# A change to a kernel

A Trainium2 kernel in raw Bass. Each change is traced through the code before it is run; then its result is given, and at the end why.

## The inputs

From the reference program:

~~~python
D_MODEL = 1024
BATCH = 1
SEQ = 256
DEPTH = 2
N_EVEN = (DEPTH + 1) // 2
N_ODD = DEPTH // 2
NORM_EPS = 1e-6
HEAD_DIM = 64
ROPE_DIM = HEAD_DIM // 4
ROPE_THETA = 500000.0
MASK_NEG = -1e30
RWKV_HEADS = 8
RWKV_WIDTH = RWKV_HEADS * HEAD_DIM
RWKV_DECAY_RANK = 32
RWKV_A_RANK = 32
RWKV_GATE_RANK = 96
RWKV_GN_EPS = 64e-5
RWKV_COLS = 3 * RWKV_WIDTH + RWKV_DECAY_RANK + RWKV_A_RANK + RWKV_GATE_RANK
RWKV_SPLITS = [RWKV_WIDTH, 2 * RWKV_WIDTH, 3 * RWKV_WIDTH, 3 * RWKV_WIDTH + RWKV_DECAY_RANK, 3 * RWKV_WIDTH + RWKV_DECAY_RANK + RWKV_A_RANK]
NSA_Q_HEADS = 8
NSA_KV_HEADS = 2
NSA_GROUP = NSA_Q_HEADS // NSA_KV_HEADS
NSA_WIDTH = NSA_Q_HEADS * HEAD_DIM
NSA_KV_WIDTH = NSA_KV_HEADS * HEAD_DIM
NSA_COLS = NSA_WIDTH + 6 * NSA_KV_WIDTH + 3 * NSA_Q_HEADS
NSA_SPLITS = [NSA_WIDTH + i * NSA_KV_WIDTH for i in range(7)]
CMP_BLOCK = 32
CMP_STRIDE = 16
CMP_HIDDEN = 2 * HEAD_DIM
SLC_BLOCK = 64
SLC_TOPN = 16
SLC_Q_CHUNK = 64
WINDOW = 512
WIN_BLOCK = 128
~~~

The reference program's inputs, by name, type and shape:

~~~text
x: float32 [1, 256, 1024]
norm_mix: float32 [2, 1024]
norm_ffn: float32 [2, 1024]
norm_final: float32 [1024]
hyb_w_in: float32 [1, 1024, 3000]
hyb_w_out: float32 [1, 1024, 1024]
rwkv_mu: float32 [1, 1696]
rwkv_w0: float32 [1, 512]
rwkv_w_up: float32 [1, 32, 512]
rwkv_a0: float32 [1, 512]
rwkv_a_up: float32 [1, 32, 512]
rwkv_g_up: float32 [1, 96, 512]
rwkv_k_k: float32 [1, 512]
rwkv_k_a: float32 [1, 512]
rwkv_r_k: float32 [1, 8, 64]
rwkv_gn_w: float32 [1, 512]
rwkv_gn_b: float32 [1, 512]
nsa_pe_k: float32 [1, 32, 64]
nsa_w1_k: float32 [1, 2048, 128]
nsa_b1_k: float32 [1, 128]
nsa_w2_k: float32 [1, 128, 64]
nsa_pe_v: float32 [1, 32, 64]
nsa_w1_v: float32 [1, 2048, 128]
nsa_b1_v: float32 [1, 128]
nsa_w2_v: float32 [1, 128, 64]
ssm_w_in: float32 [1, 1024, 5152]
ssm_conv_w: float32 [1, 4, 3072]
ssm_conv_b: float32 [1, 3072]
ssm_dt_bias: float32 [1, 32]
ssm_a_log: float32 [1, 32]
ssm_d: float32 [1, 32]
ssm_norm_w: float32 [1, 2048]
ssm_w_out: float32 [1, 2048, 1024]
moe_wg: float32 [2, 1024, 4]
moe_bg: float32 [2, 4]
moe_we: float32 [2, 1024, 32]
moe_be: float32 [2, 32]
moe_w_gate: float32 [2, 32, 1024, 512]
moe_w_up: float32 [2, 32, 1024, 512]
moe_w_down: float32 [2, 32, 512, 1024]
~~~

## The kernel

This version passes the check below. Parts that the changes do not touch are left out, as marked.

~~~python
import math
import numpy as np
import concourse.bass as bass
from concourse import mybir
from contextlib import ExitStack
F32 = mybir.dt.float32
F32R = mybir.dt.float32r
U32 = mybir.dt.uint32
I32 = mybir.dt.int32
ALU = mybir.AluOpType
ACT = mybir.ActivationFunctionType
AX = mybir.AxisListType
P = 128
D = 1024
SEQ = 256
HALVES = SEQ // P
# ... lines 17 to 19 left out
HEADS, HD = 8, 64
RW = HEADS * HD
W_RANK, A_RANK, G_RANK = 32, 32, 96
# ... lines 23 to 40 left out
CAP, CAP_S = 64, 32
# ... lines 42 to 52 left out
    at, out = 0, {}
# ... lines 54 to 57 left out
CHK = 64
# ... lines 59 to 73 left out
def shape_tables():
    c = np.zeros((P, NCONST), np.float32)
    def put(name, v):
        at, n = CONST[name]
# ... lines 78 to 99 left out
    tok = i[:, None] + P * np.arange(HALVES)[None, :]
# ... lines 101 to 112 left out
    put("levT", np.tile(lev[:CHK].transpose(2, 1, 0), (2, 1, 1)))
# ... lines 114 to 117 left out
    def one(self, mark=None):
        self.n += 1
        if mark is not None:
            assert mark not in self.new, mark
            self.new[mark] = (self.key, self.n)
        return 1
def build(nc, a, known, new):
# ... lines 125 to 128 left out
    pe_done, act_done, dve_done, pool_done = sem("pe_done"), sem("act_done"), sem("dve_done"), sem("pool_done")
    sems = {"pe": pe_done, "act": act_done, "dve": dve_done, "pool": pool_done}
    E = {k: Count(k, new) for k in sems}
    PE, AC, DV, PO = E["pe"], E["act"], E["dve"], E["pool"]
    def at(*mark):
        who, n = known.get(mark, ("pe", 1))
        return sems[who], n
# ... lines 136 to 156 left out
    def take(pe, *job, pool=tuple(range(8))):
        n = turn["n"].get(pool, 0)
        turn["n"][pool] = n + 1
        b = pool[n % len(pool)]
        if turn["last"][b] is not None:
            pe.wait_ge(*at("read", *turn["last"][b]))
        turn["last"][b] = job
        new[("bank",) + job] = ("pe", b)
        return bank[b]
    def bank_of(*job):
        return bank[known.get(("bank",) + job, ("pe", 0))[1]]
    def rep(ap, n, axis=1):
        ap = ap.unsqueeze(axis)
        shape = list(ap.shape)
        shape[axis] = n
        return ap.to_broadcast(shape)
# ... lines 173 to 206 left out
    def inverse(dve, tag, t, std, rstd):
        dve.wait_ge(*at("std", tag, t))
        nc.vector.reciprocal(rstd[:, t:t + 1], std[:, t:t + 1]).then_inc(dve_done, DV.one(("rstd", tag, t)))
# ... lines 210 to 248 left out
    def load(eng, name, dst, src):
        loads[name] += 16
        eng.dma_start(dst, src).then_inc(s_ld[name], 16)
# ... lines 252 to 361 left out
    zlo, lo3 = hyb("zlo", [P, 2, SEQ + 1]), hyb("lo3", [P, 2, SEQ])
# ... lines 363 to 383 left out
    cmx = hyb("cmx", [P, 2 * HEADS])
# ... lines 385 to 396 left out
    cum, exc, dd = R4("cum"), R4("exc"), R4("dd")
    scl = hyb("scl", [P, 4, NCHK])
    hyb_carried = hyb.slots()
    kp = R4("kp")
# ... lines 401 to 417 left out
    ar = front[:, 0:2 * D].rearrange("p (c x s) -> p c x s", c=4, x=2)
# ... lines 419 to 421 left out
    SL = HALVES * HEADS
    wr = [b[:, :].rearrange("p (k n) -> p k n", k=KD) for b in (even, odd)]
    akr, wu = (even[:, 2 * D * i:2 * D * (i + 1)].rearrange("p (n x s) -> p n x s", n=SL, x=2) for i in range(2))
    xr_ = odd[:, 0:2 * D].rearrange("p (n x s) -> p n x s", n=SL, x=2)
    lv = odd[:, 2 * D:4 * D].rearrange("p (b n s) -> p b n s", b=2, n=SL)
    nrb = flat(z[:, :, :], "c", "t")[:, 0:3 * D].rearrange("p (n x s) -> p n x s", n=SL, x=3)
    qkf = flat(qk[:, :, :, :], "t", "n", "d")
    bh, kh = (qkf[:, D * i:D * (i + 1)].rearrange("p (c t) -> p c t", c=4) for i in range(2))
    kk2, rk = exc, dcy
    slots64 = lambda x: flat(x[:, :, :], "c", "t").rearrange("p (n s) -> p n s", n=SL)
    tri, triT, prod = slots64(amt), slots64(kk), slots64(kp)
# ... lines 433 to 435 left out
    S = dd[:, :, :].rearrange("p j (c s) -> p j c s", c=4)
    gsq = prod.rearrange("p (t n) i -> p t n i", t=HALVES)
    r4, k4, v4 = zz[:, 0:4, :], zz[:, 4:8, :], zz[:, 8:12, :]
    g_up = par[0:G_RANK, RW:2 * RW]
# ... lines 440 to 451 left out
    NR, NK, NV = 0, 1, 2
# ... lines 453 to 456 left out
    slot = lambda t, e, c: t * HEADS + e * 4 + c
    at64 = lambda q: slice(CHK * q, CHK * q + CHK)
    head = lambda e, c: slice((2 * c + e) * HD, (2 * c + e + 1) * HD)
    chunk = lambda t, q: slice(t * P + CHK * q, t * P + CHK * (q + 1))
    tok = lambda t: slice(t * P, (t + 1) * P)
    @block.sync
    def _(sp):
# ... lines 464 to 494 left out
        sp.wait_ge(*at("gup", 1))
# ... lines 496 to 518 left out
    def _(dve):
        V = nc.vector
        def go(ins, *mark):
            ins.then_inc(dve_done, DV.one(mark or None))
        def did(ins, *mark):
            go(ins, *mark)
            dve.wait_ge(dve_done, DV.n)
        def shifted(g, j):
            dve.wait_ge(*at("read", "feat", g, j))
            c0 = 4 * g + 2 * j
            did(V.tensor_tensor(zz[:, c0:c0 + 2, :], z[:, c0:c0 + 2, 0:SEQ], z[:, c0:c0 + 2, 1:SEQ + 1],
                                ALU.subtract))
            for c in (c0, c0 + 1):
                go(V.scalar_tensor_tensor(out=zz[:, c, :], in0=zz[:, c, :], scalar=FT("mu")[:, c:c + 1],
                                          in1=z[:, c, 1:SEQ + 1], op0=ALU.mult, op1=ALU.add), "zz", c)
        def shifted_lo(i, n, mu):
            dve.wait_ge(*at("read", "lo", i))
            did(V.tensor_tensor(lo3[0:n, i, :], zlo[0:n, i, 0:SEQ], zlo[0:n, i, 1:SEQ + 1], ALU.subtract))
            go(V.scalar_tensor_tensor(out=lo3[0:n, i, :], in0=lo3[0:n, i, :], scalar=FT(mu, n),
                                      in1=zlo[0:n, i, 1:SEQ + 1], op0=ALU.mult, op1=ALU.add), "zlo", i)
        def rope(x, cos, sin, t4, *mark):
# ... lines 540 to 544 left out
            go(V.tensor_tensor(x2, t4[2], t4[3], ALU.add), *mark)
        def scores(i):
            t, br, g = UNITS[i]
            w = P * (t + 1)
            if i >= 2:
                dve.wait_ge(*at("ptT", i - 2, UNITS[i - 2][0]))
            mask = C("causal")[:, P:2 * P] if t == 0 else C("causal")
            for e in range(2):
                dve.wait_ge(*at("s", i, e))
                go(V.scalar_tensor_tensor(out=pr[:, i % 2, 2 * e:2 * e + 2, 0:w],
                                          in0=bank_of("s", i, e)[:, 0:2 * w].rearrange("p (m k) -> p m k", m=2),
                                          scalar=SCALE, in1=rep(mask, 2), op0=ALU.mult, op1=ALU.add),
                   "read", "s", i, e)
            dve.wait_ge(dve_done, DV.n)
            go(V.tensor_reduce(nmx[:, i, :], pr[:, i % 2, :, 0:w], AX.X, ALU.max, negate=True), "nmx", i)
        gv = gts[:, :, :].rearrange("p t (n b) -> p t n b", b=3)
        def weighted(i):
            t, br, g = UNITS[i]
            w = P * (t + 1)
            dve.wait_ge(*at("exp", i))
            did(V.reciprocal(den[:, i, :], den[:, i, :]))
            did(V.tensor_tensor(den[:, i, :].rearrange("p (e m) -> p e m", e=2),
                                den[:, i, :].rearrange("p (e m) -> p e m", e=2),
                                gv[:, t, g * GQ:(g + 1) * GQ, br + 1].rearrange("p (m e) -> p e m", e=2), ALU.mult))
            go(V.tensor_tensor(pr[:, i % 2, :, 0:w], pr[:, i % 2, :, 0:w], rep(den[:, i, :], w, 2), ALU.mult),
               "weighted", i)
# ... lines 571 to 588 left out
        for t in range(HALVES):
            for q in range(KD // 4):
                dve.wait_ge(*at("turn", "mix0", t, q))
                go(V.tensor_tensor(uT[:, 4 * q:4 * q + 4, tok(t)],
# ... lines 593 to 602 left out
        trig = [rep(C(n).rearrange("p (t d) -> p t d", t=HALVES), 2 * HEADS, 2) for n in ("cos", "sin")]
# ... lines 604 to 607 left out
        for g in range(KV):
            for half in range(2):
                go(V.tensor_tensor(blk[:, 16 * half:16 * half + 16, g * NCMP:(g + 1) * NCMP],
                                   cT[:, g, 16 * half:16 * half + 16 * NCMP].rearrange("d (n b) -> d b n", b=16),
                                   rep(pe_[:, 16 * half:16 * half + 16], NCMP, 2), ALU.add), "blk", g, half)
        shifted_lo(0, W_RANK + A_RANK, "mu_wa")
        shifted_lo(1, G_RANK, "mu_g")
        shifted(NK, 0)
# ... lines 616 to 618 left out
        shifted(NK, 1)
# ... lines 620 to 629 left out
        for c in range(4):
            dve.wait_ge(*at("dcy", c))
            go(V.tensor_tensor_scan(cum[:, c, :], C("scankeep"), dcy[:, c, :], 0.0, ALU.mult, ALU.add))
        dve.wait_ge(dve_done, DV.n)
        dve.wait_ge(*at("ksum"))
        go(V.tensor_scalar(rn[:, :], bank_of("ksum")[0:HEADS, 0:SEQ], 1e-24, None, ALU.max), "read", "ksum")
        go(V.tensor_tensor(exc[:, :, :], cum[:, :, :], dcy[:, :, :], ALU.subtract), "logs")
# ... lines 637 to 640 left out
            dve.wait_ge(*at("amt", c))
        did(V.scalar_tensor_tensor(out=kp[:, :, :], in0=amt[:, :, :], scalar=-1.0, in1=rep(FT("k_a"), SEQ, 2),
                                   op0=ALU.add, op1=ALU.mult))
        go(V.scalar_tensor_tensor(out=kp[:, :, :], in0=kp[:, :, :], scalar=1.0, in1=k4, op0=ALU.add,
                                  op1=ALU.mult))
        dve.wait_ge(*at("ksqrt"))
        go(V.reciprocal(rn[:, :], rn[:, :]), "rn")
        shifted(NR, 0)
        scores(0)
        for e in range(2):
            dve.wait_ge(*at("sc", e))
            for t in range(HALVES):
                go(V.scalar_tensor_tensor(out=pc[:, e, t], in0=bank_of("sc", e)[
                    :, 4 * NCMP * t:4 * NCMP * (t + 1)].rearrange("p (m c) -> p m c", m=4), scalar=SCALE,
                    in1=rep(cpen[:, t, :], 4), op0=ALU.mult, op1=ALU.add), *(("read", "sc", e) if t else ()))
        dve.wait_ge(dve_done, DV.n)
# ... lines 657 to 663 stand in the diff
                               bank_of("rnb", j)[:, :].rearrange("p (c t) -> p c t", c=2), ALU.mult),
               "read", "rnb", j)
        dve.wait_ge(dve_done, DV.n)
        did(V.tensor_tensor(bh, kk[:, :, :], amt[:, :, :], ALU.mult))
        dve.wait_ge(*at("exps"))
# ... lines 669 to 685 stand in the diff
        for e in range(2):
            dve.wait_ge(*at("nn", e))
            go(V.tensor_tensor(split(tri)[:, :, e],
                               bank_of("nn", e)[:, :].rearrange("p (t c s) -> p t c s", t=HALVES, c=4),
# ... lines 690 to 719 stand in the diff
                    continue
                for g in range(2):
                    dve.wait_ge(*at(name, l, g))
                    sl = dst[:, HEADS * g:HEADS * g + HEADS, :]
                    go(V.tensor_tensor(sl, bank_of(name, l, g)[:, :].rearrange("p (c s) -> p c s", s=CHK), sl,
                                       ALU.add), "read", name, l, g)
            dve.wait_ge(dve_done, DV.n)
        weighted(1)
        scores(2)
        compressed_turned(0)
        grown(1)
        weighted(2)
        scores(3)
        grown(2)
        weighted(3)
        scores(4)
        compressed_turned(1)
        grown(3)
        weighted(4)
        scores(5)
        grown(4)
        weighted(5)
        scores(6)
        grown(5)
        weighted(6)
        scores(7)
        for t in range(HALVES):
            dve.wait_ge(*at("wu", t, 1))
            go(V.tensor_copy(wu[:, slot(t, 1, 0):slot(t, 1, 4), :, :],
                             bank_of("wu", t, 1)[:, :].rearrange("p (c x s) -> p c x s", c=4, x=2)),
               "read", "wu", t, 1)
        weighted(7)
# ... lines 752 to 755 left out
        def maps(j):
            dve.wait_ge(*at("qm", j))
            both = bank_of("qm", j)[:, :].rearrange("p (c x s) -> p c x s", c=4, x=2)
            if j < NCHK - 1:
                go(V.tensor_tensor(mt[:, j - 1], both[:, :, 1, :], rep(C("ident64"), 4), ALU.add), "mt", j)
            go(V.tensor_tensor(qt[:, j], both[:, :, 0, :], ar[:, :, 1, CHK * j:CHK * (j + 1)], ALU.add), "qt", j)
            new[("read", "qm", j)] = ("dve", DV.n)
        def carried(j):
            dve.wait_ge(*at("read", "g", j))
            dve.wait_ge(*at("ms", j))
            did(V.tensor_tensor(gs[:, j - 1], bank_of("ms", j)[:, 0:256].rearrange("p (c i) -> p c i", c=4),
                                gs[:, j - 1], ALU.add), "read", "ms", j)
            did(V.tensor_tensor(S[:, j + 1], gs[:, j - 1], rep(scl[:, :, j], HD, 2), ALU.mult), "S", j + 1)
# ... lines 769 to 775 left out
        for t in range(HALVES):
            rows = slice(0, P) if t else slice(CHK, P)
            dve.wait_ge(*at("read", "y", t))
            for e in range(2):
                dve.wait_ge(*at("qs", t, e))
                go(V.tensor_tensor(byhead(mixr[rows, t, :])[:, e], byhead(mixr[rows, t, :])[:, e],
                                   bank_of("qs", t, e)[rows, 0:256].rearrange("p (c i) -> p c i", c=4),
                                   ALU.add), "read", "qs", t, e)
            dve.wait_ge(dve_done, DV.n)
            did(V.tensor_reduce(st8[:, t, :], Y[:, t], AX.X, ALU.add))
# ... lines 786 to 788 left out
            did(V.tensor_reduce(st8[:, t, :], gsq[:, t], AX.X, ALU.add), "gnsum", t)
        dve.wait_ge(*at("gain"))
        for t in range(HALVES):
            dve.wait_ge(*at("gnsqrt", t))
            did(V.reciprocal(st8[:, t, :], st8[:, t, :]))
            did(V.tensor_tensor(Y[:, t], Y[:, t], rep(st8[:, t, :], HD, 2), ALU.mult))
            did(V.tensor_tensor(mixr[:, t, :], mixr[:, t, :], gate[:, t, :], ALU.mult))
            did(V.tensor_tensor(mixr[:, t, :], mixr[:, t, :], pre[:, t, :], ALU.add), "mixr", t)
    @block.gpsimd
    def _(pool):
        G = nc.gpsimd
        def go(ins, *mark):
            ins.then_inc(pool_done, PO.one(mark or None))
        pool.wait_ge(*at("read", "rb"))
        for q in range(KD // 4):
            go(G.tensor_tensor(uTs[:, 4 * q:4 * q + 4, :], uT[:, 4 * q:4 * q + 4, :], rep(rb, 4), ALU.mult), "uTs", q)
        pcs = pc[:, :, :, :, :].rearrange("p e t m c -> p (e t m) c")
        ok = C("cmpok").rearrange("p (t n) -> p t n", t=HALVES)
        cgate = cmx[:, :].rearrange("p (e t m) -> p e t m", e=2, t=HALVES)
        gv = gts[:, :, :].rearrange("p t (n b) -> p t n b", b=3)
        pool.wait_ge(*at("cshare"))
        pool.wait_ge(*at("gates"))
        for e in range(2):
            go(G.tensor_tensor(cgate[:, e], cgate[:, e],
                               gv[:, :, :, 0].rearrange("p t (m e) -> p e t m", e=2)[:, e], ALU.mult))
        pool.wait_ge(pool_done, PO.n)
        go(G.tensor_tensor(pcs, pcs, rep(cmx[:, :], NCMP, 2), ALU.mult))
        pool.wait_ge(pool_done, PO.n)
        for e in range(2):
# ... lines 818 to 829 stand in the diff
        go(G.tensor_tensor(heads_(pre), heads_(vt), rep(bon[:, :, :].rearrange("p t n -> p (t n)"), HD, 2), ALU.mult))
        masked(2)
        pool.wait_ge(*got("par"))
        pool.wait_ge(pool_done, PO.n)
        go(G.tensor_tensor(pre, pre, rep(gn_b, HALVES), ALU.add))
        masked(3)
        pool.wait_ge(*at("read", "gup", 1))
        pool.wait_ge(pool_done, PO.n)
        go(G.tensor_tensor(pre, pre, gate[:, :, :], ALU.mult))
        masked(4)
        pool.wait_ge(pool_done, PO.n)
        go(G.tensor_tensor(gate[:, :, :], gate[:, :, :], rep(gn_w, HALVES), ALU.mult), "gain")
        router_weighted(pool, 0)
    @block.scalar
    def _(act):
        A = nc.scalar
# ... lines 846 to 852 left out
        def by_token_read(dst, src, t, *mark):
            act.wait_ge(*at("rstd", "mix0", t))
            A.activation(dst, src, ACT.Identity, scale=rstd[:, t:t + 1]).then_inc(act_done, AC.one(mark or None))
# ... lines 856 to 875 left out
        for t in range(HALVES):
            act.wait_ge(*at("nsa", 0, t))
            by_token_read(qk[:, t, 0:HEADS, :], bank_of("nsa", 0, t)[:, :].rearrange("p (n d) -> p n d", d=HD), t,
# ... lines 879 to 881 left out
        for t in range(HALVES):
            act.wait_ge(*at("nsa", 1, t))
            b = bank_of("nsa", 1, t)
            by_token_read(qk[:, t, HEADS:2 * HEADS, :].rearrange("p (n x) d -> p n x d", x=2),
# ... lines 886 to 906 left out
        A.activation(lo3[0:W_RANK, 0, :], lo3[0:W_RANK, 0, :], ACT.Tanh).then_inc(act_done, AC.one(("tanh",)))
        act.wait_ge(*at("zlo", 1))
        A.activation(lo3[0:G_RANK, 1, :], lo3[0:G_RANK, 1, :], ACT.Sigmoid).then_inc(act_done,
                                                                                  AC.one(("sgate",)))
# ... lines 911 to 929 left out
        for name, dst, bias in (("wup", dcy, "w0"), ("aup", amt, "a0")):
            for j in range(2):
                act.wait_ge(*at(name, j))
                for c in (2 * j, 2 * j + 1):
                    A.activation(dst[:, c, :], bank_of(name, j)[:, (c % 2) * SEQ:(c % 2 + 1) * SEQ], ACT.Sigmoid,
                                 bias=FT(bias)[:, c:c + 1]).then_inc(
                        act_done, AC.one(("dcy" if dst is dcy else "amt", c)))
# ... lines 937 to 939 left out
        columns_read(NR, 0)
        act.wait_ge(*at("logs"))
        A.activation(dd[:, :, :], cum[:, :, :], ACT.Exp, scale=DECAY).then_inc(act_done, AC.one())
        A.activation(exc[:, :, :], exc[:, :, :], ACT.Exp, scale=DECAY).then_inc(act_done, AC.one())
        act.wait_ge(act_done, AC.n)
        A.activation(cum[:, :, :], cum[:, :, :], ACT.Exp, scale=-DECAY).then_inc(act_done, AC.one(("exps",)))
        exps(0)
        for t in range(HALVES):
            act.wait_ge(*at("gup", t))
            A.copy(gate[:, t, :], bank_of("gup", t)[:, :]).then_inc(act_done, AC.one(("read", "gup", t)))
        columns_read(NR, 1)
        act.wait_ge(*at("cexp_in"))
        A.activation(pc[:, :, :, :, :], pc[:, :, :, :, :], ACT.Exp).then_inc(act_done, AC.one(("cexp",)))
        columns_read(NV, 0)
        exps(1)
        columns_read(NV, 1)
        weights_read(0)
        def attention_read(t):
            act.wait_ge(*at("attended", 2 * t + 1))
            A.copy(srcn[:, :, tok(t)].rearrange("p (m e) t -> p e m t", e=2),
# ... lines 960 to 962 left out
        def by_slot(name, dst, t):
            act.wait_ge(*at(name, t))
            A.copy(dst[:, slot(t, 0, 0):slot(t, 2, 0), :].rearrange("p (e c) s -> p e c s", e=2),
                   byslot(bank_of(name, t))).then_inc(act_done, AC.one(("read", name, t)))
        def by_token(name, dst, t):
            act.wait_ge(*at(name, t))
            A.copy(dst[:, t, :], bank_of(name, t)[:, :]).then_inc(act_done, AC.one(("read", name, t)))
        def products_read(l):
            for g in range(2):
                act.wait_ge(*at("prod", l, 1))
                if l > 1:
                    act.wait_ge(*at("dTT", l - 1, 1))
                A.copy(prod[:, HEADS * g:HEADS * g + HEADS, :],
                       bank_of("prod", l, g)[:, :].rearrange("p (c s) -> p c s", s=CHK)).then_inc(
                    act_done, AC.one(("read", "prod", l, g)))
        act.wait_ge(*at("bon"))
        A.copy(bon[:, :, :], bank_of("bon")[:, 0:2 * HEADS].rearrange("p (t n) -> p t n", t=2)).then_inc(
# ... lines 980 to 1029 left out
        for t in range(HALVES):
            act.wait_ge(*at("turnr", t))
            A.copy(srcr[:, :, tok(t)], bank_of("turnr", t)[:, :].rearrange("p (k t) -> p k t", k=4)).then_inc(
                act_done, AC.one(("read", "turnr", t)))
    @block.tensor
    def _(pe):
        T = nc.tensor
        left, right = (0, 1, 2, 3), (4, 5, 6, 7)
# ... lines 1038 to 1049 left out
        def by_channels(g, kind, j):
            w = weights(g)
            b = take(pe, "feat", kind, j, pool=left)
            for c in range(2):
                for k in range(KD):
                    i = T.matmul(b[:, c * SEQ:(c + 1) * SEQ], w[:, k, (2 * j + c) * P:(2 * j + c + 1) * P],
                                 uTs[:, k, :], start=(k == 0), stop=(k == KD - 1))
            i.then_inc(pe_done, PE.one(("feat", kind, j)))
            if j:
                new[("group", g)] = ("pe", PE.n)
# ... lines 1060 to 1068 left out
        for t in range(HALVES):
            pe.wait_ge(s_ld[("x", "x1")[t]], 16)
            for q in range(KD // 4):
                turned(("turn", "mix0", t, q), [h[:, t, tok(4 * q + k)] for k in range(4)], left)
        def as_loaded(g, pieces):
            bs = [take(pe, "nsa", g, t, pool=left) for t in range(HALVES)]
            for k in range(KD):
# ... lines 1076 to 1079 left out
                for t in range(HALVES):
                    i = T.matmul(bs[t][:, :], uT[:, k, tok(t)], wr[g][:, k, :], start=(k == 0), stop=(k == KD - 1))
# ... lines 1082 to 1085 left out
        b = take(pe, "rb", pool=right)
        for t in range(HALVES):
            pe.wait_ge(*at("u", "mix0", t))
            i = T.matmul(b[:, tok(t)], front[:, 0:P], diag[:, t, :], start=True, stop=True)
# ... lines 1090 to 1093 left out
        turned(("cT",), [nsac[:, t, tok(g)] for g in range(KV) for t in range(HALVES)], left)
        pe.wait_ge(*at("uTs", 1))
        for x, (o, m) in enumerate(LO):
            b = take(pe, "lo", x, pool=left)
# ... lines 1098 to 1103 left out
        for j in range(2):
            turned(("qT", j), [two(t, 4 * j + 2 * m) for m in range(2) for t in range(HALVES)], left)
        for br in range(2):
            turned(("kT", br), [two(t, HEADS + 4 * br + 2 * g) for g in range(KV) for t in range(HALVES)], left)
        by_channels(3, NK, 0)
        pe.wait_ge(*at("blk", 1, 1))
        pe.wait_ge(s_ld["nsa1"], 32)
        bs = [take(pe, "hid", "part", x, pool=left) for x in range(2)]
        for l in range(CBLK):
            q = slice(BLK * (l % 4), BLK * (l % 4) + BLK)
            for x in range(2):
                rows = slice(HD * x, HD * x + HD)
                i = T.matmul(bs[x][q, 0:P], blk[rows, l, :], w1[rows, l, :], start=(l < 4), stop=(l >= CBLK - 4))
        i.then_inc(pe_done, PE.one(("hid", "parts")))
        w = weights(3)
        b = take(pe, "feat", NK, 1, pool=left)
        for c in range(2):
# ... lines 1121 to 1123 left out
            if c == 0:
                pe.wait_ge(*at("read", "hid", "part", 1))
                f = take(pe, "hid", "mm", pool=left)
# ... lines 1127 to 1133 left out
        for x, name in enumerate(("wup", "aup")):
            lo = slice(W_RANK * x, W_RANK * (x + 1))
            for j in range(2):
                b = take(pe, name, j, pool=right)
                for c in (2 * j, 2 * j + 1):
                    i = T.matmul(b[:, (c % 2) * SEQ:(c % 2 + 1) * SEQ], par[lo, c * P:(c + 1) * P], lo3[lo, 0, :],
# ... lines 1140 to 1142 left out
        b = take(pe, "cmp", pool=left)
# ... lines 1144 to 1149 left out
        b = take(pe, "ksum", pool=left)
        for c in range(4):
            i = T.matmul(b[0:HEADS, 0:SEQ], C("headsum")[:, HEADS * c:HEADS * c + HEADS], kk2[:, c, :],
# ... lines 1153 to 1155 left out
        b = take(pe, "kcT", pool=left)
# ... lines 1157 to 1160 left out
        by_channels(4, NR, 0)
        def scores(i):
            t, br, g = UNITS[i]
            w = P * (t + 1)
            bs = [take(pe, "s", i, e, pool=left if i < 2 else inner) for e in range(2)]
            for m in range(2):
                for e in range(2):
                    o = T.matmul(bs[e][:, m * w:(m + 1) * w], qT[at64(e), 2 * g + m, tok(t)],
                                 kT[at64(e), br, g, 0:w], start=True, stop=True)
                    if m:
                        o.then_inc(pe_done, PE.one(("s", i, e)))
        def weights_turned(i):
            pe.wait_ge(*at("weighted", i))
            for q in range(UNITS[i][0] + 1):
                turned(("ptT", i, q), [pr[:, i % 2, n, tok(q)] for n in range(GQ)], inner if i else left)
        out = {}
        def attended(pair):
# ... lines 1178 to 1182 left out
            for q in range(t + 1):
                for g in range(KV):
                    v0 = br * KV * HD + g * HD
                    i = T.matmul(out[t][at64(g), :], nsav[:, q, v0:v0 + HD],
# ... lines 1187 to 1195 left out
                i.then_inc(pe_done, PE.one(("pcT", t, e)))
        def compressed_out(t):
            pe.wait_ge(*at("read", "pcT", t, 1))
            weights = pcT.rearrange("p (e m) s -> p e m s", e=2)
            for g in range(KV):
                i = T.matmul(out[t][at64(g), :].rearrange("p (e m s) -> p e m s", e=2, m=2), cmpv[:, g, :],
                             weights[:, :, 2 * g:2 * g + 2, :], start=False, stop=False)
            i.then_inc(pe_done, PE.one(("oc", t)))
        pe.wait_ge(*at("read", "kT", 1))
        scores(0)
        pe.wait_ge(*at("read", "kcT"))
        bs = [take(pe, "sc", e, pool=left) for e in range(2)]
        for t in range(HALVES):
            for m in range(4):
                for e in range(2):
                    i = T.matmul(bs[e][:, (4 * t + m) * NCMP:(4 * t + m + 1) * NCMP], qT[at64(e), m, tok(t)],
# ... lines 1212 to 1223 stand in the diff
            for c in (2 * j, 2 * j + 1):
# ... lines 1225 to 1243 stand in the diff
            for c in range(4):
                for e in range(2):
                    for q in range(2):
                        i = T.matmul(bs[e][at64(q), (t * 4 + c) * CHK:(t * 4 + c + 1) * CHK],
                                     ar[at64(e), c, 0, chunk(t, q)], bh[at64(e), c, chunk(t, q)],
# ... lines 1249 to 1259 stand in the diff
                    i = T.matmul(bs[e][at64(1 - q), c * CHK:(c + 1) * CHK],
                                 bh[at64(e), c, chunk(1, q)], ar[at64(e), c, 0, chunk(1, q)], start=True, stop=True)
        i.then_inc(pe_done, PE.one(("crossed",)))
        pe.wait_ge(*at("rk"))
        b = take(pe, "bon", pool=right)
        for t in range(HALVES):
            for c in range(4):
# ... lines 1267 to 1273 stand in the diff
        b = take(pe, "at", 1, pool=right)
        for c in range(4):
            for q in range(2):
                i = T.matmul(b[at64(1 - q), c * P:(c + 1) * P], ar[:, c, 0, chunk(1, q)], ident, start=True,
                             stop=True)
        i.then_inc(pe_done, PE.one(("at", 1)))
        def squares(bs, left_, right_, source, to):
            for n in range(HEADS):
                for q in range(2):
                    for g in bs:
                        i = T.matmul(bs[g][at64(to(g, q)), n * CHK:(n + 1) * CHK],
                                     left_[at64(source(g, q)), HEADS * g + n, :],
                                     right_[at64(source(g, q)), HEADS * g + n, :], start=True, stop=True)
            return i
        straight = lambda g, q: q
        crossed = lambda g, q: q if g == 0 else 1 - q
        def products(l):
            pe.wait_ge(*at("lvl", l))
# ... lines 1292 to 1295 left out
            bs = {g: take(pe, "prod", l, g, pool=right) for g in range(2)}
            squares(bs, lv[:, l % 2], tri, straight, crossed).then_inc(pe_done, PE.one(("prod", l, 1)))
            new[("prod", l, 0)] = new[("prod", l, 1)]
        def grown(l):
            pe.wait_ge(*at("read", "prod", l, 1))
            if l > 1:
                pe.wait_ge(*at("read", "dTT", l - 1, 1))
            if l < LAST:
                bs = {g: take(pe, "dT", l, g, pool=right) for g in range(2)}
                squares(bs, triT, prod, crossed, straight).then_inc(pe_done, PE.one(("dT", l, 1)))
                new[("dT", l, 0)] = new[("dT", l, 1)]
            for g in range(2):
                squares({g: take(pe, "dTT", l, g, pool=right)}, prod, triT, crossed, crossed).then_inc(
                    pe_done, PE.one(("dTT", l, g)))
        scores(2)
# ... lines 1311 to 1313 left out
        for t in range(HALVES):
            turned(("vt", t), [v4[:, c, tok(t)] for c in range(4)], right)
        compressed_turned(0)
        grown(1)
        scores(3)
# ... lines 1319 to 1322 left out
        for t in range(HALVES):
            turned(("kt", t), [kh[:, c, tok(t)] for c in range(4)], right)
        grown(2)
        scores(4)
# ... lines 1327 to 1329 left out
        pe.wait_ge(*at("read", "kar", 1, 1))
        bs = [take(pe, "akv", t, pool=right) for t in range(HALVES)]
        for e in range(2):
            for c in range(4):
                for q in range(2):
                    for t in range(HALVES):
                        i = T.matmul(bs[t][at64(crossed(t, q)), (4 * e + c) * HD:(4 * e + c + 1) * HD],
                                     akr[at64(q), slot(t, e, c), 0, :], vt[at64(q), t, head(e, c)],
# ... lines 1338 to 1342 left out
        scores(5)
# ... lines 1344 to 1347 left out
        scores(6)
# ... lines 1349 to 1351 left out
        scores(7)
# ... lines 1353 to 1358 left out
        for e in range(2):
            bs = [take(pe, "wu", t, e, pool=right) for t in range(HALVES)]
            for c in range(4):
                for q in range(2):
                    for t in range(HALVES):
                        half = at64(crossed(t, q))
                        i = T.matmul(bs[t][at64(q), 2 * c * CHK:2 * (c + 1) * CHK], triT[half, slot(t, e, c), :],
                                     flat(xr_[half, slot(t, e, c), :, :], "x", "s"), start=True, stop=True)
            i.then_inc(pe_done, PE.one(("wu", 1, e)))
            new[("wu", 0, e)] = new[("wu", 1, e)]
        def gains_queries(j):
            t, q = j // 2, j % 2
            t2, q2 = (j + 1) // 2, (j + 1) % 2
            b, b2 = take(pe, "g", j, pool=right), take(pe, "qm", j + 1, pool=right)
            for c in range(4):
                for e in range(2):
                    o = b[at64(e), c * HD:(c + 1) * HD]
                    T.matmul(o, nrb[at64(q), slot(t, e, c), 2, :], wu[at64(q), slot(t, e, c), 1, :], start=True,
                             stop=False)
                    T.matmul(b2[at64(e), 2 * c * CHK:2 * (c + 1) * CHK], wu[at64(q2), slot(t2, e, c), 0, :],
                             flat(nrb[at64(q2), slot(t2, e, c), 1:3, :], "x", "s"), start=True, stop=True)
                    i = T.matmul(o, kt[at64(q), t, head(e, c)], vt[at64(q), t, head(e, c)], start=False, stop=True)
            i.then_inc(pe_done, PE.one(("g", j)))
            new[("qm", j + 1)] = new[("g", j)]
        def within(t):
            b = take(pe, "y", t, pool=right)
            for e in range(2):
                for c in range(4):
                    for q in range(2):
                        o = b[at64(q), head(e, c)]
                        T.matmul(o, nrb[at64(q), slot(t, e, c), 1, :], wu[at64(q), slot(t, e, c), 1, :],
                                 start=True, stop=False)
                        i = T.matmul(o, akr[at64(q), slot(t, e, c), 1, :], vt[at64(q), t, head(e, c)],
                                     start=False, stop=True)
            i.then_inc(pe_done, PE.one(("y", t)))
        def carried(j, bs, last):
            q = j % 2
            for c in range(4):
                for e in range(2):
                    i = T.matmul(bs[e][at64(q), c * HD:(c + 1) * HD], qt[at64(e), j, c, :], S[at64(e), j, c, :],
# ... lines 1399 to 1401 left out
        def step(j):
            pe.wait_ge(*at("S", j))
            pe.wait_ge(*at("mt", j))
            b = take(pe, "ms", j, pool=right)
            for c in range(4):
                for e in range(2):
                    i = T.matmul(b[at64(e), c * HD:(c + 1) * HD], mt[at64(e), j - 1, c, :], S[at64(e), j, c, :],
# ... lines 1409 to 1485 left out
    def experts(layer, name, then, closes):
# ... lines 1487 to 1567 left out
            def go(ins, *mark):
                ins.then_inc(dve_done, DV.one(mark or None))
            def did(ins, *mark):
                go(ins, *mark)
                dve.wait_ge(dve_done, DV.n)
# ... lines 1573 to 1625 left out
        def ranked_dve(dve):
            nc.vector.tensor_scalar(rank[:, :, :], bank_of("rank", tag)[:, 0:HALVES * EXPERTS].rearrange(
                "p (t e) -> p t e", t=HALVES), MISS, None, ALU.add).then_inc(dve_done, DV.one(("read", "rank", tag)))
        def weights_dve(dve):
            V = nc.vector
            def go(ins):
                ins.then_inc(dve_done, DV.one())
# ... lines 1633 to 1648 left out
            def did(ins):
                ins.then_inc(dve_done, DV.one())
                dve.wait_ge(dve_done, DV.n)
# ... lines 1652 to 1687 left out
        def over_sync(sp, ps, b0, tau):
            for s in range(OVER):
# ... lines 1690 to 1692 left out
                for c in range(CHUNKS):
                    if s >= OVER_RING:
                        sp.wait_ge(ps.s["used"], USES * (b0 + s - OVER_RING) + FREED[c])
                    slot = over_slot(s, c)
# ... lines 1697 to 1699 left out
        def act_pass(act, ps, b0, p0, plan, opens=False):
            S = ps.s
            def evict_x(half, gathered, taken, t, small):
                act.wait_ge(S[gathered], p0 + t + 1)
                dst, n = (xg_s, CAP_S) if small else (xg, CAP)
# ... lines 1705 to 1740 left out
            def did(ins):
                ins.then_inc(dve_done, DV.one())
                dve.wait_ge(dve_done, DV.n)
# ... lines 1744 to 1832 left out
        def pe_pass(pe, ps, b0, p0, plan, piece, opens, closes):
# ... lines 1834 to 1866 left out
            def project(odd, t, at_piece):
                for k in range(KD):
                    for m in range(2):
                        slot, landed, n = at_piece(2 * (k // 4) + m)
# ... lines 1871 to 1878 left out
            def project_s(odd, t, at_piece, between=None):
                for half in range(2):
# ... lines 1881 to 1883 left out
                    for kk in range(2):
                        for part in range(2):
                            k = 2 * part + kk
                            for m in range(2):
                                slot, landed, n = at_piece(2 * half + m)
# ... lines 1889 to 1905 left out
            def down(at_piece):
                for c in (4, 5):
                    slot, landed, count_ = at_piece(c)
# ... lines 1909 to 1916 left out
            def down_s(at_piece):
                for half in range(2):
                    slot, landed, count_ = at_piece(4 + half)
# ... lines 1920 to 2026 left out
        def _(pe):
            def body(tau):
                def piece(s, c):
                    slot = over_slot(s, c)
# ... lines 2031 to 2148 left out
    def _(pool):
# ... lines 2150 to 2161 left out
        def squares_added(g):
            pool.wait_ge(*at("square", g))
            G.tensor_tensor(sq2[:, 0:2, :], sq2[:, 0:2, :], sq2[:, 2:4, :], ALU.add).then_inc(pool_done, PO.one())
            pool.wait_ge(pool_done, PO.n)
            G.tensor_tensor(sq2[:, 0, :], sq2[:, 0, :], sq2[:, 1, :], ALU.add).then_inc(
# ... lines 2167 to 2176 left out
        V = nc.vector
        def go(ins, *mark):
            ins.then_inc(dve_done, DV.one(mark or None))
        def did(ins, *mark):
            go(ins, *mark)
            dve.wait_ge(dve_done, DV.n)
# ... lines 2183 to 2240 left out
            go(V.tensor_copy(h[:, t, :], sums[:, t, :]), "read", "sums", t)
# ... lines 2242 to 2246 left out
        go(V.scalar_tensor_tensor(out=dtv[:, :, :], in0=ad[:, :, :], scalar=-2.0, in1=dtv[:, :, :],
                                  op0=ALU.mult, op1=ALU.add), "nabs")
        dve.wait_ge(*at("ln1p"))
        did(V.tensor_tensor(dtv[:, :, :], dtv[:, :, :], ad[:, :, :], ALU.add), "dtok")
        go(V.scalar_tensor_tensor(out=ad[:, :, :], in0=dtv[:, :, :], scalar=-1.0,
                                  in1=rep(mpar[:, MH:2 * MH], HALVES), op0=ALU.mult, op1=ALU.mult), "ad")
# ... lines 2253 to 2433 left out
        T = nc.tensor
# ... lines 2435 to 2454 left out
        def pair(i, pool=tuple(range(8))):
# ... lines 2456 to 2660 left out
        at, _ = ROWS[f"rb{i}"]
# ... lines 2662 to 2675 left out
~~~

## The check

Each version is built for the chip and then run in the instruction-level simulator with its race detector on. The run must end, and the outputs must be finite and agree with the reference within bounds. A version can fail by a data race, a semaphore race, a deadlock, NaN or inf, wrong values, a read of memory that it has not written, or a refusal by the build. The simulator fills memory that was never written with NaN and refuses most reads of bytes that still belong to an earlier tile. The race detector takes semaphore waits and drains, with what follows from them, as order. Queue order serves between TensorE's matmuls and transposes, except in the row-tile case below; on another engine it does not order a compute instruction's write after an earlier compute instruction's read, whatever the distance. It also counts as data races, when nothing orders them, two engines on one PSUM bank and 32-partition quadrant, reads included; two matmuls from different row tiles of one tiling mode into one bank and quadrant; and two Pool instructions in which different Q7 cores both read or both write the same 16 partitions, the cores being counted from each operand's start partition. A wait on an engine's compute instruction covers its earlier compute instructions. Most reads of SBUF or PSUM bytes last written under another tensor's name are refused, padding included.

## Change 1, to the kernel above

~~~diff
--- before.py
+++ after.py
@@ -657,7 +657,6 @@
         pcs = pc[:, :, :, :, :].rearrange("p e t m c -> p (e t m) c")
         did(V.tensor_reduce(cmx[:, :], pcs, AX.X, ALU.max))
         go(V.tensor_tensor(pcs, pcs, rep(cmx[:, :], NCMP, 2), ALU.subtract), "cexp_in")
-        shifted(NR, 1)
         for j in range(2):
             dve.wait_ge(*at("rnb", j))
             go(V.tensor_tensor(kk[:, 2 * j:2 * j + 2, :], kk[:, 2 * j:2 * j + 2, :],
@@ -669,17 +668,12 @@
         go(V.tensor_tensor(bh, bh, cum[:, :, :], ALU.mult))
         go(V.scalar_tensor_tensor(out=ar[:, :, 0, :], in0=kk[:, :, :], scalar=-1.0, in1=exc[:, :, :],
                                   op0=ALU.mult, op1=ALU.mult), "ab")
+        go(V.tensor_tensor(kh, kp[:, :, :], cum[:, :, :], ALU.mult), "kh")
+        shifted(NR, 1)
+        dve.wait_ge(dve_done, DV.n)
         go(V.tensor_tensor(ar[:, :, 1, :], r4, dd[:, :, :], ALU.mult), "rt")
-        go(V.tensor_tensor(kh, kp[:, :, :], cum[:, :, :], ALU.mult), "kh")
-        go(V.tensor_tensor(rk[:, :, :], r4, kp[:, :, :], ALU.mult), "rk")
         go(V.tensor_copy(scl[:, :, :], dd[:, :, :].rearrange("p c (j s) -> p c j s", s=CHK)[:, :, :, CHK - 1]),
            "scl")
-        dve.wait_ge(*at("cexp"))
-        did(V.tensor_reduce(cmx[:, :], pcs, AX.X, ALU.add))
-        go(V.reciprocal(cmx[:, :], cmx[:, :]), "cshare")
-        shifted(NV, 0)
-        weighted(0)
-        scores(1)
         split = lambda ap: ap.rearrange("p (t e c) s -> p t e c s", t=HALVES, e=2)
         lev0, levT = C("lev0"), C("levT").rearrange("p (l s) -> p l s", s=CHK)
         pair = C("strict_upto").rearrange("p (x s) -> p x s", x=2)
@@ -690,30 +684,36 @@
                                rep(rep(lev0, 4), HALVES), ALU.mult), "read", "nn", e)
         dve.wait_ge(dve_done, DV.n)
         go(V.tensor_tensor(tri, tri, rep(C("ident64"), SL), ALU.add), "tri0")
+        go(V.tensor_tensor(rk[:, :, :], r4, kp[:, :, :], ALU.mult), "rk")
+        dve.wait_ge(*at("cexp"))
+        did(V.tensor_reduce(cmx[:, :], pcs, AX.X, ALU.add))
+        go(V.reciprocal(cmx[:, :], cmx[:, :]), "cshare")
+        shifted(NV, 0)
+        weighted(0)
+        scores(1)
+        def against_read(name, dst, t):
+            for e in range(2):
+                dve.wait_ge(*at(name, t, e))
+                go(V.tensor_tensor(dst[:, slot(t, e, 0):slot(t, e, 4), 0:2, :],
+                                   bank_of(name, t, e)[:, :].rearrange("p (c x s) -> p c x s", c=4, x=2),
+                                   rep(pair, 4), ALU.mult), "read", name, t, e)
+        against_read("bar", nrb, 0)
+        against_read("kar", akr, 0)
+        dve.wait_ge(dve_done, DV.n)
+        go(V.tensor_tensor(triT[:, 0:HEADS, :], nrb[:, 0:HEADS, 0, :], rep(levT[:, 0], HEADS), ALU.mult))
         shifted(NV, 1)
+        against_read("kar", akr, 1)
         dve.wait_ge(dve_done, DV.n)
-        for t in range(HALVES):
-            for e in range(2):
-                dve.wait_ge(*at("bar", t, e))
-                go(V.tensor_tensor(nrb[:, slot(t, e, 0):slot(t, e, 4), 0:2, :],
-                                   bank_of("bar", t, e)[:, :].rearrange("p (c x s) -> p c x s", c=4, x=2),
-                                   rep(pair, 4), ALU.mult), "read", "bar", t, e)
-        dve.wait_ge(dve_done, DV.n)
-        go(V.tensor_tensor(lv[:, 1], nrb[:, :, 0, :], rep(levT[:, 1], SL), ALU.mult), "lvl", 1)
-        go(V.tensor_tensor(triT[:, 0:HEADS, :], nrb[:, 0:HEADS, 0, :], rep(levT[:, 0], HEADS), ALU.mult))
+        against_read("bar", nrb, 1)
         dve.wait_ge(*at("crossed"))
         for e in range(2):
             go(V.tensor_tensor(triT[:, slot(1, e, 0):slot(1, e, 4), :],
                                bank_of("crossed", e)[:, 0:4 * CHK].rearrange("p (c s) -> p c s", s=CHK),
                                rep(levT[:, 0], 4), ALU.mult), "read", "crossed", e)
         dve.wait_ge(dve_done, DV.n)
+        go(V.tensor_tensor(lv[:, 1], nrb[:, :, 0, :], rep(levT[:, 1], SL), ALU.mult), "lvl", 1)
         go(V.tensor_tensor(triT, triT, rep(C("ident64"), SL), ALU.add), "triT0")
-        for t in range(HALVES):
-            for e in range(2):
-                dve.wait_ge(*at("kar", t, e))
-                go(V.tensor_tensor(akr[:, slot(t, e, 0):slot(t, e, 4), :, :],
-                                   bank_of("kar", t, e)[:, :].rearrange("p (c x s) -> p c x s", c=4, x=2),
-                                   rep(pair, 4), ALU.mult), "read", "kar", t, e)
+        go(V.tensor_tensor(lv[:, 0], nrb[:, :, 0, :], rep(levT[:, 2], SL), ALU.mult), "lvl", 2)
         def grown(l):
             for name, dst in (("dT", tri), ("dTT", triT)):
                 if name == "dT" and l == LAST:
@@ -818,12 +818,9 @@
             go(G.tensor_tensor(pc[:, e], pc[:, e], rep(ok, 4, 2), ALU.mult), "pc", e)
         levT = C("levT").rearrange("p (l s) -> p l s", s=CHK)
         def masked(l):
-            if l > 1:
-                pool.wait_ge(*at("prod", l - 1, 1))
+            pool.wait_ge(*at("prod", l - 1, 1))
             go(G.tensor_tensor(lv[:, (l + 1) % 2], nrb[:, :, 0, :], rep(levT[:, l + 1], SL), ALU.mult),
                "lvl", l + 1)
-        pool.wait_ge(*at("read", "bar", 1, 1))
-        masked(1)
         pool.wait_ge(*at("read", "bon"))
         pool.wait_ge(*at("read", "vt", 1))
         heads_ = lambda ap: ap.rearrange("p t (n i) -> p (t n) i", i=HD)
@@ -1212,12 +1209,6 @@
                                  kcT[at64(e), m // 2, :], start=True, stop=True)
                     if t and m == 3:
                         i.then_inc(pe_done, PE.one(("sc", e)))
-        pe.wait_ge(*at("sgate"))
-        for t in range(HALVES):
-            b = take(pe, "gup", t, pool=right)
-            T.matmul(b[:, :], lo3[0:G_RANK, 1, tok(t)], g_up, start=True, stop=True).then_inc(
-                pe_done, PE.one(("gup", t)))
-        by_channels(4, NR, 1)
         pe.wait_ge(*at("rn"))
         for j in range(2):
             b = take(pe, "rnb", j, pool=right)
@@ -1225,19 +1216,22 @@
                 i = T.matmul(b[:, (c % 2) * SEQ:(c % 2 + 1) * SEQ], C("headspread", HEADS)[:, c * P:(c + 1) * P],
                              rn[:, :], start=True, stop=True)
             i.then_inc(pe_done, PE.one(("rnb", j)))
-        by_channels(5, NV, 0)
-        scores(1)
-        def against(name, left_):
-            for t in range(HALVES):
-                bs = [take(pe, name, t, e, pool=right) for e in range(2)]
-                for c in range(4):
-                    for e in range(2):
-                        for q in range(2):
-                            i = T.matmul(bs[e][at64(q), 2 * c * CHK:2 * (c + 1) * CHK].rearrange(
-                                "p (x s) -> p x s", x=2), left_[at64(e), c, chunk(t, q)],
-                                ar[at64(e), c, :, chunk(t, q)], start=True, stop=True)
-                            if c == 3 and q == 1:
-                                i.then_inc(pe_done, PE.one((name, t, e)))
+        pe.wait_ge(*at("sgate"))
+        for t in range(HALVES):
+            b = take(pe, "gup", t, pool=right)
+            T.matmul(b[:, :], lo3[0:G_RANK, 1, tok(t)], g_up, start=True, stop=True).then_inc(
+                pe_done, PE.one(("gup", t)))
+        by_channels(4, NR, 1)
+        def against(name, left_, t):
+            bs = [take(pe, name, t, e, pool=right) for e in range(2)]
+            for c in range(4):
+                for e in range(2):
+                    for q in range(2):
+                        i = T.matmul(bs[e][at64(q), 2 * c * CHK:2 * (c + 1) * CHK].rearrange(
+                            "p (x s) -> p x s", x=2), left_[at64(e), c, chunk(t, q)],
+                            ar[at64(e), c, :, chunk(t, q)], start=True, stop=True)
+                        if c == 3 and q == 1:
+                            i.then_inc(pe_done, PE.one((name, t, e)))
         pe.wait_ge(*at("ab"))
         bs = [take(pe, "nn", e, pool=right) for e in range(2)]
         for t in range(HALVES):
@@ -1249,11 +1243,16 @@
                                      start=True, stop=True)
                         if t == 1 and c == 3 and q == 1:
                             i.then_inc(pe_done, PE.one(("nn", e)))
+        by_channels(5, NV, 0)
+        scores(1)
+        pe.wait_ge(*at("rt"))
+        against("bar", bh, 0)
+        against("kar", kh, 0)
         by_channels(5, NV, 1)
+        against("kar", kh, 1)
         weights_turned(0)
-        pe.wait_ge(*at("rt"))
-        against("bar", bh)
-        bs = [take(pe, "crossed", e, pool=right) for e in range(2)]
+        against("bar", bh, 1)
+        bs = [take(pe, "crossed", e, pool=left) for e in range(2)]
         for c in range(4):
             for e in range(2):
                 for q in range(2):
@@ -1267,7 +1266,6 @@
                 i = T.matmul(b[:, t * HEADS + 2 * c:t * HEADS + 2 * c + 2], rk[:, c, tok(t)], rkw[:, c, :],
                              start=True, stop=True)
         i.then_inc(pe_done, PE.one(("bon",)))
-        against("kar", kh)
         for t in range(HALVES):
             turned(("bt", t), [bh[:, c, tok(t)] for c in range(4)], right)
         turned(("at", 0), [ar[:, c, 0, tok(0)] for c in range(4)], right)
~~~

### Trace

1. Hunks in order.
- DVE a: `shifted(NR, 1)` leaves its place before the rnb reads.
- DVE b: `kh` is computed before `rt`. `shifted(NR, 1)` and a `dve_done` wait go in front of `rt`. `rk`, the cmx sum, `shifted(NV, 0)`, `weighted(0)` and `scores(1)` move behind the nn reads.
- DVE c: bar and kar reads are split by t into the order bar0, kar0, (NV,1), kar1, bar1. `lvl 2` (`lv[:, 0]`) is now written on DVE.
- Pool: `masked(1)` and its wait on `("read","bar",1,1)` go.
- PE: rnb comes before gup and feat NR 1. nn comes before feat NV 0 and scores(1). The order is bar0, kar0, NV 1, kar1, ptT 0, bar1, crossed. `crossed` moves from pool `right` to `left`.

2. Is `r4` complete when `rt` reads it? `shifted(NR, 1)` writes `zz[:, 2:4]`: the subtract is closed by `did`, and the two `go` ops are followed by `dve.wait_ge(dve_done, DV.n)` before `rt`. `dd` comes from ACT, and `dve.wait_ge(*at("exps"))` stands earlier. Ordered.

3. Does PE see `kh`? `against("kar", kh, 0)` waits only on `rt`. `kh` is issued before `rt` on DVE, and a wait on `rt` covers earlier ones. `bh` and `ar[:, :, 0]` are also earlier. `nn` needs bh and ab, and `pe.wait_ge(*at("ab"))` gives both.

4. nrb aliases z. Can the bar0 write hit z columns still to be read? Each slot is 3·64 = 192 elements. Slots 0..7 cover flat 0..1535. A z row is 257 long (reads reach `1:SEQ + 1`), so rows 10 and 11 begin at 2570 and 2827. bar0 therefore touches rows 0 to 5 only: NR (0..3) and NK (4, 5). The last reader there is `shifted(NR, 1)`, closed by the wait before `rt`. `shifted(NV, 1)` and ACT's `columns_read(NV, 1)` use rows 10 and 11, untouched so far.

5. bar1 writes slots 8..15, flat 1536..3071, over rows 10 and 11. After `shifted(NV, 1)` and the kar1 reads stands `dve.wait_ge(dve_done, DV.n)`, then `against_read("bar", nrb, 1)`. The write-after-read is closed.

6. nrb x=2 is filled from the later turned bt, as the operand of gains. Could that come before `shifted(NV, 1)` has read z? The right ring has four banks. Its jobs run rnb0, rnb1, gup0, gup1, nn0, nn1, bar00, bar01, kar00, kar01, kar10, kar11, bar10, bar11, bon, bt0, bt1, at0, at1. Each take waits for the read of the job four back, so bt0 waits on `("read","kar",1,1)`. That read stands behind `shifted(NV, 1)` on DVE. Ordered, whichever engine evacuates bt0 after PE.

7. akr lies in `even`, the group 4 weights. The first kar read waits on `("kar",0,0)`, issued on PE after `by_channels(4, NR, 1)`; TensorE matmuls complete in program order, as the Trainium skill's TensorE page says. lv lies in `odd`, the group 5 weights. Both lvl writes come after waits on bar 1 and crossed, issued after `by_channels(5, NV, 1)`. No weight is overwritten early.

8. tri, triT and prod alias amt, kk and kp. tri is written after `did(... bh, kk, amt ...)`. triT's first half is written after ab, and several `dve_done` waits intervene. rk now reads kp later. ACT writes prod only after `("prod", l, 1)`, and PE issues that after `pe.wait_ge(*at("rk"))`. rk itself overwrites dcy, whose readers (scan, subtract) were closed long before.

9. triT order: slots 0..7 are written early from nrb slots 0..7, after a wait. The crossed halves follow, then a wait, then the identity add. `lv[:, 1]` and `lv[:, 0]` read all of nrb x=0 after that same wait. The removed `masked(1)` wrote `lv[:, (1+1)%2]` = `lv[:, 0]` with `levT[:, 2]`; the new line has the same slot and table.

10. Does Pool lose the order on nrb? `masked(2)` writes `lv[:, 1]` after `("prod", 1, 1)`. `products(1)` waits on `lvl 1`, and DVE issued that after waiting for all bar reads. `masked(3)` writes `lv[:, 0]` after prod 2, which waits on `lvl 2`, now a DVE mark. Pool's writes of `pre` follow `("read","vt",1)`; PE issues vt after at0, whose take waited on `("read","bar",1,1)`. The lost wait is covered.

11. kar 1 1 is now read before bar1, so PE's wait on `("read","kar",1,1)` no longer implies bar. `within` reads nrb x=1. The at0 take on `("read","bar",1,1)` precedes it on PE, so the order holds. v4 for vt is covered by the same take.

12. Left ring: s00, s01, sc0, sc1, NR1, NV0, s10, s11, NV1, ptT of unit 0, crossed. NR1 waits on s00, NV0 on s01, s10 on sc0, NV1 on NR1. With one ptT take, crossed0 and crossed1 wait on s10 and s11; with two, on s11 and NV1. All those reads precede. `turn["last"]` is kept per bank, so a later take from `inner` or another pool also waits for `("read","crossed",e)`, which DVE marks. The choice of the `out` banks is in left-out lines.

13. Row tiles: crossed uses rows `at64(e)` into bank e only, and so do nn, bar and kar. An earlier occupant is closed by its read. No two row tiles share a bank here.

14. Deadlock? DVE rnb needs PE rnb, which needs rn. ACT issues exps before the gup reads. PE gup needs sgate and aup reads. feat NR 1 is then read by ACT, after which DVE can issue rt. PE nn needs only ab, issued before DVE blocks on NR 1. ACT then needs cexp_in (early) and feat NV 0, which PE issues after nn and before rt.

15. Continued: DVE cexp, NV 0 and scores(1) release ACT's `exps(1)`, and ACT reads NV 1. PE NV 1 comes before kar1, and its take needs only NR 1. kar1 takes need bar0 reads; bar1 takes need kar0 reads. DVE has issued each before the wait that depends on it. ptT 0 needs `weighted(0)`, already passed. There is no cycle.

16. cmx: the subtract reads it and the sum overwrites it. Waits on `dve_done` stand between. The wait for triT0 on PE is in left-out lines; that mark keeps its name.

17. Every suspicion closes. The riskiest access is the early write of nrb slots 0..7 over z, closed by the range 0..1535 against 2570 and by the wait before `rt`. The forecast is a pass, with residual risk in left-out aliases and the `out` bank choice.

Verdict before the run: it passes the check (chance of passing: 83 in 100).

### Result

The version passed the check. It also gave the right result on a Trainium2 chip.

## Why change 1 passed

A near version failed with a data race:

~~~text
RaceCondition: Single-core race (core 0)
WRITE(z_132) without proper synchronization with prior op READ(z_132) which is DVE instruction #104, but this WRITE is only synchronized with DVE instructions through #103.
[cut]
~~~

From that version to this one:

~~~diff
--- before.py
+++ after.py
@@ -704,4 +704,5 @@
         shifted(NV, 1)
         against_read("kar", akr, 1)
+        dve.wait_ge(dve_done, DV.n)
         against_read("bar", nrb, 1)
         dve.wait_ge(*at("crossed"))
~~~

The easiest place to break is the bar1 read in `against_read("bar", nrb, 1)`. `nrb` is `flat(z[:, :, :], "c", "t")[:, 0:3 * D]`, so it overlays z. The slots for t=1, e=1 start at 12·192 = 2304 and are written up to element 3007. The two `scalar_tensor_tensor` ops of `shifted(NV, 1)` read z rows 10 and 11, which begin at 2570 and 2827 with rows of 257. Only the subtract in `shifted` is closed by `did`; these two ops use `go` and are not waited for.

By the rule the check states, queue order on VectorE does not order a write after an earlier read. `dve.wait_ge(dve_done, DV.n)` before the bar1 reads therefore supplies the order.

The near version lacks exactly that line. Its message reports a write to `z_132` ordered only through DVE #103 while #104 reads it. Likely #103 is the subtract and #104 the first `scalar_tensor_tensor`. The kar1 reads in between wait on PE but add no wait on these DVE ops, and `take` for bar 1 1 waits only on `("read","kar",0,1)`, which is older than `shifted(NV, 1)`.

The bar0 reads may run earlier: slots 0..7 end below 1536 and touch only rows 0 to 5, whose last reader `shifted(NR, 1)` is followed by a wait before `rt`.

The trace in hindsight. The forecast was right, and step 5 decided it: it names the wait between `shifted(NV, 1)` and bar1, the line the near version lacks. One false phrase stands there: step 5 says bar1 runs "over rows 10 and 11". Its span 1536..3071 covers rows 5 to 11. Rows 8 and 9 are read by `shifted(NV, 0)`, and the `dve_done` wait before the `triT` write closes those. The ring counts in steps 6 and 12 recount correctly. Steps 6 (evacuation of bt), 12 (`out` banks) and 16 (triT0 wait) lean on left-out lines; the pass settles those doubts for the simulator, and the chip gave the right result.

To carry over. When reads from PSUM are reordered and their destination overlays an older buffer, compute which old rows each write covers, and look for a completion wait after the last un-waited reader of those rows, even when both are on VectorE.
